# A change to a kernel

A Trainium2 kernel in raw Bass. Each change is traced through the code before it is run; then its result is given, and at the end why.

## The inputs

From the reference program:

~~~python
D_MODEL = 1024
BATCH = 1
SEQ = 512
DEPTH = 2
DEC_BATCH = 8
DEC_SEQ = 1
PAST_LEN = 2048
PAGE_SIZE = 128
MIX_HALF = D_MODEL // 2
SC_WIDTH = MIX_HALF
SC_K = 3
GLA_HEADS = 4
GLA_DV = MIX_HALF // GLA_HEADS
GLA_DK = GLA_DV // 2
GLA_RANK = 16
GLA_TAU = 16.0
GLA_CHUNK = 16
FOX_HEADS = 8
FOX_HD = MIX_HALF // FOX_HEADS
Q_BLOCK = 128
FOX_BIAS_LO = 3.0
FOX_BIAS_HI = 12.0
CF_WIDTH = MIX_HALF
CF_K = 31
D_FF = ((8 * D_MODEL + 3 * 256 - 1) // (3 * 256)) * 256
DN_ALPHA = (2 * DEPTH) ** 0.25
DN_BETA = (8 * DEPTH) ** -0.25
EPS = 1e-5
AB_SPLITS = (SC_WIDTH, SC_WIDTH, SC_WIDTH, GLA_HEADS * GLA_DK, GLA_HEADS * GLA_DK, GLA_HEADS * GLA_DV, GLA_HEADS * GLA_DV, GLA_RANK)
CD_SPLITS = (FOX_HEADS * FOX_HD, FOX_HEADS * FOX_HD, FOX_HEADS * FOX_HD, FOX_HEADS, CF_WIDTH, CF_WIDTH)
F32 = jnp.float32
kernel_name = 'hybrid_conv_gla_fox_conformer_step'
~~~

The reference program's inputs, by name, type and shape:

~~~text
x_prompt: float32 [1, 512, 1024]
x_sample: float32 [8, 1, 1024]
state_conv_a: float32 [8, 2, 512]
state_gla: float32 [8, 4, 64, 128]
cache_k: float32 [160, 128, 8, 64]
cache_v: float32 [160, 128, 8, 64]
cache_logf: float32 [160, 128, 8]
state_conv_d: float32 [8, 30, 512]
page_table: int32 [8, 16]
ab_w_in: float32 [1024, 3088]
ab_conv_w: float32 [3, 512]
gla_w_gate2: float32 [16, 256]
gla_b_gate: float32 [256]
gla_norm_g: float32 [128]
ab_w_out: float32 [1024, 1024]
cd_w_in: float32 [1024, 2568]
fox_b_f: float32 [8]
cf_conv_w: float32 [31, 512]
cf_conv_b: float32 [512]
cf_ln_g: float32 [512]
cf_ln_b: float32 [512]
cd_w_out: float32 [1024, 1024]
ffn_w_in: float32 [2, 1024, 5632]
ffn_w_out: float32 [2, 2816, 1024]
ln_g: float32 [2, 2, 1024]
ln_b: float32 [2, 2, 1024]
~~~

## The kernel

This version passes the check below. Parts that the changes do not touch are left out, as marked.

~~~python
from contextlib import ExitStack
import numpy as np
import concourse.bass as bass
from concourse import mybir
F32 = mybir.dt.float32
F32R = mybir.dt.float32r
BF16 = mybir.dt.bfloat16
I32 = mybir.dt.int32
ALU = mybir.AluOpType
ACT = mybir.ActivationFunctionType
AX = mybir.AxisListType.X
P = 128
D = 1024
KD = D // P
TP = 512
TS = 8
T = TP + TS
# ... lines 18 to 22 left out
KF = DFF // P
HALF_KF = KF // 2
ALPHA = float(4 ** 0.25)
EPS = 1e-5
GUESS = 3
CENTERED = (3, 4, 0, 5, 1, 6, 2, 7)
CENTERED_AT = {4: (0, 1, 2), 5: (3, 4), 6: (5, 6), 7: (7,)}
NEG = -1e30
GC = TP // P
# ... lines 32 to 37 stand in the diff
TILES_CD = 20
AB_V, AB_Q, AB_K, AB_CG, AB_HV, AB_BG, AB_G = 0, 4, 6, 8, 12, 16, 20
CD_Q, CD_K, CD_V, CD_GATE, CD_A = 0, 4, 8, 12, 16
_PARAMS = [("ln_g", 32), ("ln_b", 32), ("conv_a", 12), ("conv_d", 124), ("cf_b", 4), ("cf_g", 4), ("cf_lb", 4),
           ("b_gate", 2), ("norm_g", 1), ("b_f", 1), ("w_gate2", 256), ("w_r", 128), ("w_f", 320)]
PARAM_AT, _n = {}, 0
for _name, _w in _PARAMS:
    PARAM_AT[_name] = _n
    _n += _w
PARAM_COLS = _n
# ... lines 48 to 50 left out
def bass_hybrid_step(nc, A, O):
    with ExitStack() as ctx:
        base = (nc.sbuf_base + 31) // 32 * 32
        def at(name, shape, offset, dt=F32):
            return nc.alloc_sbuf_tensor_at(name, shape, dt, offset=base + offset)
        def sem(name):
            return ctx.enter_context(nc.semaphore(name))
        TB = T * 4
        x = at("x", [P, KD, T], 0)
        o_xs = KD * TB
        xh = at("xh", [P, KD, T], o_xs, F32R)
        xl = at("xl", [P, KD, T], o_xs + KD * TB, F32R)
        o_w = o_xs + 2 * KD * TB
# ... lines 64 to 76 left out
        par = keep("par", [P, PARAM_COLS])
# ... lines 78 to 84 left out
        conv_a_state = keep("conv_a_state", [P, 4, TS, 2])
        tap_t = at("tap_t", [P, 4 - DVE_TILES, TP], small[0])
        o_lf_pages = small[0]
# ... lines 88 to 97 left out
        assert base + small[0] <= nc.sbuf_usable_end, (base + small[0], nc.sbuf_usable_end)
        def par_of(name, w):
            return par[:, PARAM_AT[name]:PARAM_AT[name] + w]
# ... lines 101 to 110 left out
        assert base + small[0] <= nc.sbuf_usable_end, (base + small[0], nc.sbuf_usable_end)
# ... lines 112 to 118 left out
        kwtok = at("kwtok", [P, GC, 256], o_xs)
        gla_s = at("gla_s", [P, GC, 2, P], o_xs + 4096)
        sam_q = at("sam_q", [P, NB, 2, 32], o_xs + 8192)
        sam_copy = at("sam_copy", [P, 512], o_xs + 10240)
# ... lines 123 to 130 left out
        qk = [at("qk0", [P, 2, TP], o_lf_pages), at("qk1", [P, 2, TP], o_gate_t)]
        vsam = at("vsam", [NB, 512], o_rstd)
        pj2 = at("pj2", [P, TILES_CD, T], o_z)
        U_PAD = CF_TAPS - 1
        upad = at("upad", [P, 4, U_PAD + TP], o_z + CD_A * TB)
        o_k = o_z + TILES_CD * TB + 384
        assert 4 * (U_PAD + TP) * 4 <= 4 * TB + 384
        pages = at("pages", [P, 4, 4, 512], o_k)
        o_d = o_k + 32768
        lf_later = at("lf_later", [P, PAGES, 64], o_d)
        frow = [at(f"frow{i}", [40, T], o) for i, o in enumerate((o_gate_t, o_gate_t + TB, o_d + 8448, o_d + 8448 + TB,
                                                                  o_d + 8448 + 2 * TB))]
        squares_d = at("squares_d", [P, 4, T], o_k)
# ... lines 144 to 150 stand in the diff
        grow = at("grow", [P, 512], o_xs + 20480)
        hrow = at("hrow", [P, 512], o_xs + 22528)
        q_st = [at(f"q_st{i}", [P, 512], o) for i, o in enumerate((o_xs + 16384, o_gate_t))]
        v_st = [at(f"v_st{i}", [P, GC, P], o) for i, o in enumerate((o_xs + 18432, o_gate_t + TB))]
        k_st = [at("k_st0", [P, 512], o_xs + 28672), rstd]
        o_hsel = o_d + 8448 + 3968
        assert o_hsel + 4096 <= o_z + zone
        hsel = [at(f"hsel{i}", [P, 2, 512], o) for i, o in enumerate((o_xs + 24576, o_hsel))]
        score_rows = at("score_rows", [P, 512], o_d + 8448 + TB)
        v_rows = at("v_rows", [P, 512], o_xs + 30720)
        assert 30720 + 2048 <= 2 * KD * TB
        p_blocks = at("p_blocks", [P, 2, PAGES, 32], o_d + 4352)
        ps = ctx.enter_context(nc.psum_tensor("ps", [P, 8, 512], F32))
# ... lines 164 to 166 left out
        conv_d_in = sem("conv_d_in")
        w_landed = [sem(f"w_landed{i}") for i in range(RAW)]
        w_rounded = sem("w_rounded")
        w_rest = sem("w_rest")
        slot_used = sem("slot_used")
        x_hi = sem("x_hi")
        x_split = sem("x_split")
        acc_free = [sem(f"acc_free{i}") for i in range(2)]
        dve_own = sem("dve_own")
# ... lines 176 to 182 stand in the diff
        ln_added = sem("ln_added")
        ln_middle = sem("ln_middle")
        ln_squared = sem("ln_squared")
        ln_sum = sem("ln_sum")
        ln_centered = sem("ln_centered")
        ln_sq = sem("ln_sq")
        ln_var = sem("ln_var")
        ln_veps = sem("ln_veps")
        ln_std = sem("ln_std")
        ln_scaled = sem("ln_scaled")
        ln_out = sem("ln_out")
# ... lines 194 to 211 left out
        f_sum, f_pre, f_log, f_done, later_in, later_sum, decay_ready, rows_used, q_staged, ks_copied, kt_done, p_staged, v_masked = (
            sem(n) for n in ("f_sum", "f_pre", "f_log", "f_done", "later_in", "later_sum", "decay_ready", "rows_used", "q_staged", "ks_copied",
                          "kt_done", "p_staged", "v_masked"))
        fox_staged, s_ready, neg_max, exp_done, p_ready, p_turned, pt_copied, pv_done, o_evac = (
            sem(n) for n in ("fox_staged", "s_ready", "neg_max", "exp_done", "p_ready", "p_turned", "pt_copied", "pv_done", "o_evac"))
        self_in, self_sum = sem("self_in"), sem("self_sum")
        page_in = [sem(f"page_in{i}") for i in range(4)]
        lf_in = sem("lf_in")
# ... lines 220 to 226 stand in the diff
        for name, slots, tiles in (("ab_in", 24, 24), ("ab_out", 8, 8), ("f0_in", 44, 44), ("f0_out", 16, 8),
                                   ("cd_in", 20, 20), ("cd_out", 8, 8), ("f1_in", 44, 44), ("f1_out", 16, 8)):
            PH[name] = (s0, slots, t0, tiles)
            s0, t0 = s0 + slots, t0 + tiles
        SLOTS = s0
        BLOCKS = {"f0_out": HALF_KF, "f1_out": HALF_KF}
        def halves(ap):
            return ap.rearrange("p (h n) -> p h n", h=2)
        @block.sync
        def _(sp):
            for c in range(2):
                sp.dma_start(x[:, 4 * c:4 * c + 4, :], A["xt"][:, 4 * c:4 * c + 4, :]).then_inc(x_in, 16)
            sp.dma_start(par[:], A["params"]).then_inc(par_in, 16)
# ... lines 240 to 291 left out
            def values(b):
                for half in range(2):
                    page_slots(A["cache_v"], b * PAGES + 8 * half, [b * 4 + (32 + 2 * half), b * 4 + (33 + 2 * half)])
# ... lines 295 to 297 left out
            sp.dma_start(ext_d[:, :, :, 0:CF_TAPS - 1], A["conv_d_state"]).then_inc(conv_d_in, 16)
# ... lines 299 to 305 left out
            for c in range(4):
                sp.wait_ge(ln_out, 3 * KD + 4 + 2 * c + 2)
# ... lines 308 to 311 left out
        def _(act):
            own = [0]
            def link(ins):
                own[0] += 1
                ins.then_inc(act_own, 1)
                act.wait_ge(act_own, own[0])
# ... lines 318 to 365 left out
            def split_rows(src, k):
                nc.scalar.activation(xh[:, k, :], src, ACT.Copy).then_inc(x_hi, 1)
            def normalise_d():
                g, b = par_of("cf_g", 4), par_of("cf_lb", 4)
                base = LN_BASE[D_LN]
                for k in range(4):
                    act.wait_ge(ln_centered, base + k + 1)
                    nc.scalar.activation(squares_d[:, k, :], pj2[:, CD_GATE + k, :], ACT.Square).then_inc(ln_sq, 1)
                act.wait_ge(ln_veps, D_LN + 1)
                nc.scalar.activation(rstd[:], rstd[:], ACT.Sqrt, bias=eps_c[:, 0:1]).then_inc(ln_std, 1)
                for k in range(4):
# ... lines 377 to 382 stand in the diff
                    for i in CENTERED_AT.get(m, ()):
                        act.wait_ge(ln_centered, base + i + 1)
                        if i >= 2:
                            act.wait_ge(ln_added, 6 * of_d + i - 1)
                        nc.scalar.activation((gate_t if i == 0 else hid_t)[:], x[:, CENTERED[i], :], ACT.Square).then_inc(ln_sq, 1)
                return after_tile
            def product_and_squares(name, idx):
                after_tile = squares_of(idx)
                if name in BLOCKS:
# ... lines 392 to 394 left out
            def normalise_x(idx, split):
                at_g, at_b = (PARAM_AT[n] + 8 * LN_OF[idx] for n in ("ln_g", "ln_b"))
                base = LN_BASE[idx]
# ... lines 398 to 400 left out
                nc.scalar.activation(rstd[:], rstd[:], ACT.Sqrt, bias=eps_c[:, 0:1], scale=1.0 / D).then_inc(ln_std, 1)
                for k in range(KD + 1):
                    if k < KD:
                        act.wait_ge(ln_scaled, base + k + 1)
                        nc.scalar.activation(x[:, k, :], x[:, k, :], ACT.Identity, bias=par[:, at_b + k:at_b + k + 1],
                                             scale=par[:, at_g + k:at_g + k + 1]).then_inc(ln_out, 1)
                    if k > 0 and split:
                        act.wait_ge(ln_out, base + k)
                        split_rows(x[:, k - 1, :], k - 1)
# ... lines 410 to 427 left out
            for k in range(KD):
                act.wait_ge(x_in, 32)
                split_rows(x[:, k, :], k)
# ... lines 431 to 434 left out
            def linear_attention(i):
                if i == 0:
                    act.wait_ge(z_sum, 1)
                    for t in range(2):
                        last = nc.scalar.activation(halves(zpre[:, t, :]), ps[:, 4 + 2 * t:6 + 2 * t, 0:HT], ACT.Identity,
                                                    bias=par[:, PARAM_AT["b_gate"] + t:PARAM_AT["b_gate"] + t + 1])
# ... lines 441 to 443 left out
                    nc.scalar.activation(zexp[:], zexp[:], ACT.Ln, bias=1.0).then_inc(z_log, 1)
# ... lines 445 to 490 left out
            for k in range(4):
                split_rows(pj[:, AB_HV + k, :], k)
            for h in range(4):
                act.wait_ge(y_ab, h + 1)
                split_rows(gla_o[:, h, :], 4 + h)
# ... lines 496 to 500 left out
            def forget_gates():
                act.wait_ge(f_sum, 1)
                link(nc.scalar.activation(halves(frow[0][:]), ps[0:40, 4:6, 0:HT], ACT.Identity,
                                          bias=par[0:40, PARAM_AT["b_f"]:PARAM_AT["b_f"] + 1]))
                link(nc.scalar.activation(frow[1][:], frow[0][:], ACT.Abs))
                link(nc.scalar.activation(frow[1][:], frow[1][:], ACT.Exp, scale=-1.0))
                nc.scalar.activation(frow[2][:], frow[1][:], ACT.Ln, bias=1.0).then_inc(f_log, 1)
# ... lines 508 to 521 left out
            nc.scalar.activation(pj2[:, CD_GATE:CD_GATE + 4, :], pj2[:, CD_GATE:CD_GATE + 4, :], ACT.Sigmoid).then_inc(d_sig, 1)
            act.wait_ge(s_shifted, 1)
            nc.scalar.activation(s_all[:], s_all[:], ACT.Exp).then_inc(p_all, 1)
            def exps(i, u):
# ... lines 526 to 529 left out
                nc.scalar.activation(prob[:, u % 2, 0:P * (tt + 1)], ps[:, u % 2, 0:P * (tt + 1)], ACT.Exp,
                                     bias=tiny[:, u % 2:u % 2 + 1], accum_out=tiny[:, 2 + u % 2:3 + u % 2]).then_inc(exp_done, 1)
# ... lines 532 to 538 left out
            def stage(hp, at_):
                i, one = hp
                pair = i * 2 + one
                if at_ == 1:
                    nc.scalar.activation(q_st[one][:], pj2[:, bass.ds(pair, 1), 0:TP].rearrange("p o n -> p (o n)"),
                                         ACT.Copy, scale=64 ** -0.5)
                elif at_ == 0:
                    nc.scalar.activation(k_st[one][:, 0:TP], pj2[:, bass.ds(pair + CD_K, 1), 0:TP].rearrange("p o n -> p (o n)"),
# ... lines 547 to 554 left out
            act.wait_ge(v_tok, 2)
            with act.Fori(0, 2) as i:
                act.wait_ge(pv_done, i * 16 + 2)
                for part in range(5):
                    stage((i, 0), part)
                exps(i, 0)
                for u in range(16):
                    if u < 15:
                        exps(i, u + 1)
# ... lines 564 to 579 stand in the diff
            product("f1_in", gate_up("f1_in"))
            product_and_squares("f1_out", 4)
            normalise_x(4, False)
        @block.gpsimd
        def _(pool):
            def rest(n, j, b):
                pool.wait_ge(w_rounded, n + 1)
                nc.gpsimd.tensor_tensor(wl[:, j % SPLIT, 0:b * P], raw[:, j, 0:b * P],
                                        wh[:, j % SPLIT, 0:b * P].bitcast(F32), ALU.subtract).then_inc(w_rest, 1)
# ... lines 589 to 615 left out
            def hidden(name):
                m0 = 0 if name == "f0_in" else 22
                def tile(i, j):
                    if j % 2 == 1:
                        m = i * 2 + j // 2
                        pool.wait_ge(hid_hi, m0 + m + 1)
                        nc.gpsimd.tensor_tensor(hl[:, bass.ds(m, 1), :].rearrange("p o n -> p (o n)"), hid_t[:],
                                                hh[:, bass.ds(m, 1), :].rearrange("p o n -> p (o n)").bitcast(F32),
                                                ALU.subtract).then_inc(hid_split, 1)
                return tile
            def squares_added(name, idx):
                base, of_d = LN_BASE[idx], LN_OF[idx]
                def after_tile(m):
                    for i in CENTERED_AT.get(m, ()):
                        if 1 <= i < KD - 1:
                            pool.wait_ge(ln_sq, base + i + 1)
                            if i > 1:
                                pool.wait_ge(ln_added, 6 * of_d + i - 1)
                            nc.gpsimd.tensor_tensor(gate_t[:], gate_t[:], hid_t[:], ALU.add).then_inc(ln_added, 1)
# ... lines 635 to 638 left out
            def x_rest(lo):
                for k in range(KD):
                    pool.wait_ge(x_hi, lo + k + 1)
                    nc.gpsimd.tensor_tensor(xl[:, k, :], x[:, k, :], xh[:, k, :].bitcast(F32), ALU.subtract).then_inc(x_split, 1)
# ... lines 643 to 663 left out
            x_rest(3 * KD)
            product("cd_in")
            pool.wait_ge(acc_free[1], PH["cd_in"][2] // 2 + 10 + 1)
            pool.wait_ge(acc_free[0], PH["cd_in"][2] // 2 + 10 + 1)
            pool.dma_start(O["kt"], pj2[:, CD_K:CD_K + 4, :]).then_inc(out_sent, 16)
            pool.dma_start(O["vt"], pj2[:, CD_V:CD_V + 4, :]).then_inc(out_sent, 16)
            pool.wait_ge(f_done, 1)
            pool.dma_start(O["logf"], frow[2][0:8, :]).then_inc(logf_sent, 16)
            pool.wait_ge(u_ready, 1)
# ... lines 673 to 679 stand in the diff
                for t in range(DVE_TILES, 4):
                    nc.gpsimd.tensor_tensor(tap_t[:, t - DVE_TILES, :], upad[:, t, bass.ds(j, TP)],
                                            wd[:, t, bass.ds(j, 1)].to_broadcast([P, TP]), ALU.mult).then_inc(tap_product, 1)
                pool.wait_ge(tap_product, j * POOL_TILES)
# ... lines 684 to 692 stand in the diff
            squares_added("f1_out", 4)
        @block.tensor
        def _(pe):
            pe.sem_inc(slot_used, SPLIT)
            pe.sem_inc(p_turned, 2)
            pe.sem_inc(pv_done, 2)
            pe.sem_inc(pages_free, 4)
            pe.sem_inc(pv_all, 1)
# ... lines 701 to 706 left out
            def product(name, split=None, idx=None, behind_first=None, behind_tile=None, behind_body=None):
                s, slots, t, _ = PH[name]
                def body(i, first_slots=False, behind=None):
                    for j in range(4):
# ... lines 711 to 722 left out
                        else:
                            pe.wait_ge(acc_free[j % 2], t // 2 + i * 2 + j // 2 + 1)
                            out = [ps[:, 2 * (j % 2) + h, 0:HT] for h in range(2)]
                            for k in range(KD):
                                if first_slots and j == 0:
                                    pe.wait_ge(x_split, split + k + 1)
                                mm = three(out, j % 2, k, k, xh, xl, k == 0, k == KD - 1)
# ... lines 730 to 748 left out
                if idx is not None:
                    half = slots // 8
                    if start < half:
                        with pe.Fori(start, half) as i:
# ... lines 753 to 757 left out
                    start = half
                with pe.Fori(start, slots // 4) as i:
                    body(i)
            def sums(idx):
                j, base = LN_OF[idx], LN_BASE[idx]
                pe.wait_ge(ln_part, j + 1)
                nc.tensor.matmul(ps[:, 6, 0:HT], ones, rstd[:, 0:HT], start=True, stop=False)
                nc.tensor.matmul(ps[:, 7, 0:HT], ones, rstd[:, HT:T], start=True, stop=False)
                pe.wait_ge(ln_centered, base + KD)
                nc.tensor.matmul(ps[:, 6, 0:HT], ones, x[:, KD - 1, 0:HT], start=False, stop=True)
                nc.tensor.matmul(ps[:, 7, 0:HT], ones, x[:, KD - 1, HT:T], start=False, stop=True).then_inc(ln_sum, 1)
                pe.wait_ge(ln_added, 6 * j + 6)
                nc.tensor.matmul(ps[:, 4, 0:HT], ones, gate_t[:, 0:HT], start=True, stop=False)
                nc.tensor.matmul(ps[:, 5, 0:HT], ones, gate_t[:, HT:T], start=True, stop=False)
                pe.wait_ge(ln_sq, base + KD)
                nc.tensor.matmul(ps[:, 4, 0:HT], ones, hid_t[:, 0:HT], start=False, stop=True)
# ... lines 774 to 780 stand in the diff
                                              start=k == 0, stop=k == 3)
                mm.then_inc(ln_sum, 1)
                for k in range(4):
                    pe.wait_ge(ln_sq, base + k + 1)
                    for h in range(2):
                        mm = nc.tensor.matmul(ps[:, 6 + h, 0:HT], ones, squares_d[:, k, HT * h:HT * h + HT],
                                              start=k == 0, stop=k == 3)
                mm.then_inc(ln_var, 1)
            pe.wait_ge(par_in, 32)
            pe.wait_ge(x_in, 32)
            for h in range(2):
                for k in range(KD):
                    a = PARAM_AT["w_r"] + 16 * k
                    mm = nc.tensor.matmul(ps[0:16, 4 + h, 0:HT], par[:, a:a + 16], x[:, k, HT * h:HT * h + HT],
                                          start=k == 0, stop=k == KD - 1)
            mm.then_inc(r_sum, 1)
            def level_scores(l):
                half = P >> (l + 1)
# ... lines 799 to 801 left out
                for u in range(GC * 4):
# ... lines 803 to 806 left out
                    out = ps[:, bank, 64 * place:64 * place + 64].rearrange("p (n b) -> p n b", b=half)
                    mm = nc.tensor.matmul(out, rows, rows.rearrange("p (n b) -> p n b", b=2 * half)[:, :, half:],
# ... lines 809 to 820 left out
            def linear_attention(i):
                if i == 0:
                    pe.wait_ge(r_copied, 1)
                    for t in range(2):
                        for h in range(2):
                            a = PARAM_AT["w_gate2"] + P * t
                            mm = nc.tensor.matmul(ps[:, 4 + 2 * t + h, 0:HT], par[0:16, a:a + P], r_t[:, HT * h:HT * h + HT],
# ... lines 828 to 853 left out
            def sample_values(part):
                for b in range(4 * part, 4 * part + 4):
                    mm = nc.tensor.matmul(ps[:, b % 4, :], ident[0:NB, b:b + 1].to_broadcast([NB, P]), vsam[:],
# ... lines 857 to 906 left out
            for h in range(4):
# ... lines 908 to 910 left out
                mm = nc.tensor.matmul(ps[0:TS, 5, 16 + h:17 + h], rms_sq[:, h, TP:T], ones[:, 0:1], start=True, stop=True)
            mm.then_inc(rms_sum, 1)
            pe.wait_ge(rms_root, 1)
            for h in range(4):
                for c in range(GC):
                    at_ = GC * h + c
                    nc.tensor.matmul(ps[:, 4 + h, P * c:P * c + P], small_c[:, at_:at_ + 1].to_broadcast([P, P]), ident,
                                     start=True, stop=True)
                mm = nc.tensor.matmul(ps[:, 3, TS * h:TS * h + TS], small_c[0:TS, 16 + h:17 + h].to_broadcast([TS, P]),
                                      ident[0:TS, 0:TS], start=True, stop=True)
# ... lines 921 to 926 left out
            def forget_logits():
                for h in range(2):
                    for k in range(KD):
                        a = PARAM_AT["w_f"] + 40 * k
                        mm = nc.tensor.matmul(ps[0:40, 4 + h, 0:HT], par[:, a:a + 40], x[:, k, HT * h:HT * h + HT],
# ... lines 932 to 939 left out
            def key_slots(i, j, first):
# ... lines 941 to 959 left out
                if first and j == 1:
                    pe.wait_ge(later_in, 1)
                    for h in range(2):
# ... lines 963 to 967 left out
                        mm = nc.tensor.matmul(out.rearrange("p (g n) -> p g n", g=8), ones[0:8, :],
                                              small_b[0:8, None, :].to_broadcast([8, 8, 64]), start=False, stop=True)
# ... lines 970 to 974 left out
            for c in range(GC):
                for h in range(4):
                    mm = nc.tensor.transpose(ps[:, c, P * h:P * h + P], pj2[:, CD_V + h, P * c:P * c + P], ident)
# ... lines 978 to 1005 left out
            def outputs(i, u):
# ... lines 1007 to 1009 left out
                if u % 8 == 0:
                    pe.wait_ge(o_evac, i * 2 + (one + 1))
# ... lines 1012 to 1051 left out
        def _(dve):
            own = [0]
            V = nc.vector
            def link(ins):
                own[0] += 1
                ins.then_inc(dve_own, 1)
                dve.wait_ge(dve_own, own[0])
            for free in (acc_free[0], acc_free[1], hid_ready, o_evac):
# ... lines 1060 to 1070 left out
            def residual_and_center(name, idx):
                s, slots, t, tiles = PH[name]
                j, base = LN_OF[idx], LN_BASE[idx]
                done = 0
                for m in range(tiles):
                    dve.wait_ge(slot_used, SPLIT + s + (m + 1) * slots // tiles)
                    V.scalar_tensor_tensor(out=halves(x[:, m, :]), in0=halves(x[:, m, :]), scalar=ALPHA, in1=acc(m),
                                           op0=ALU.mult, op1=ALU.add).then_inc(acc_free[m % 2], 1)
                    if m > 0:
                        dve.wait_ge(acc_free[m % 2], (t + m) // 2 + 2)
                    if m == 1:
                        dve.wait_ge(acc_free[0], t // 2 + 2)
                        link(V.tensor_tensor(rstd[:], x[:, 0, :], x[:, 1, :], ALU.add))
                    elif m == 2:
                        V.tensor_tensor(rstd[:], rstd[:], x[:, 2, :], ALU.add).then_inc(ln_first, 1)
# ... lines 1086 to 1088 left out
                    if m >= 4:
                        first = done
                        while done < (3, 5, 7, 8)[m - 4]:
                            k = CENTERED[done]
                            V.scalar_tensor_tensor(out=halves(x[:, k, :]), in0=ps[:, 4:6, 0:HT], scalar=-1.0 / (P * GUESS),
                                                   in1=halves(x[:, k, :]), op0=ALU.mult, op1=ALU.add).then_inc(ln_centered, 1)
                            done += 1
                        if m < 7:
                            dve.wait_ge(ln_centered, base + done)
                            if m == 4:
                                link(V.tensor_tensor(rstd[:], x[:, CENTERED[0], :], x[:, CENTERED[1], :], ALU.add))
                                first = 2
                            for i in range(first, done):
                                last = V.tensor_tensor(rstd[:], rstd[:], x[:, CENTERED[i], :], ALU.add)
# ... lines 1103 to 1106 left out
            def normalise_x(idx):
                base = LN_BASE[idx]
                dve.wait_ge(ln_squared, LN_OF[idx] + 1)
                def center(k):
                    return V.scalar_tensor_tensor(out=halves(x[:, k, :]), in0=ps[:, 6:8, 0:HT], scalar=-1.0 / D,
                                                  in1=halves(x[:, k, :]), op0=ALU.mult, op1=ALU.add).then_inc(ln_middle, 1)
                center(0)
                dve.wait_ge(ln_var, idx + 1)
                V.scalar_tensor_tensor(out=halves(rstd[:]), in0=halves(rstd[:]), scalar=-1.0 / D, in1=ps[:, 4:6, 0:HT],
                                       op0=ALU.mult, op1=ALU.add).then_inc(ln_veps, 1)
# ... lines 1117 to 1124 left out
            def rest_rows(src, lo):
                for k in range(KD):
                    dve.wait_ge(x_hi, lo + k + 1)
                    V.tensor_tensor(xl[:, k, :], src(k), xh[:, k, :].bitcast(F32), ALU.subtract).then_inc(x_split, 1)
            def normalise_d():
                idx, n = D_LN, 4
                def src(k):
                    return pj2[:, CD_GATE + k, :]
                dve.wait_ge(ln_sum, idx + 1)
# ... lines 1134 to 1139 stand in the diff
                link(V.reciprocal(rstd[:], rstd[:]))
                dve.wait_ge(ln_centered, LN_BASE[idx] + n)
                for k in range(n):
                    V.tensor_tensor(src(k), src(k), rstd[:], ALU.mult).then_inc(ln_scaled, 1)
            def x_rows(k):
                return x[:, k, :]
            def hidden(name):
                s, _, _, _ = PH[name]
                m0 = 0 if name == "f0_in" else 22
# ... lines 1149 to 1158 left out
            rest_rows(x_rows, 0)
# ... lines 1160 to 1164 left out
            link(V.scalar_tensor_tensor(out=loga[:], in0=zpre[:], scalar=0.0, in1=zexp[:], op0=ALU.min, op1=ALU.subtract))
            V.tensor_scalar(loga[:], loga[:], 1.0 / 16.0, None, ALU.mult).then_inc(log_a, 1)
            dve.wait_ge(log_a, 1)
            for t in range(2):
                last = V.tensor_tensor_scan(gcum[:, t, :], scan_on, loga[:, t, 0:TP], 0.0, ALU.mult, ALU.add)
# ... lines 1170 to 1175 left out
            def level_diff(l):
                half = P >> (l + 1)
                g = gcum[:].rearrange("p t (n b) -> p (t n) b", b=2 * half)
                d = gdiff[:, l % 2].rearrange("p t (n b) -> p (t n) b", b=2 * half)
                mid = g[:, :, half - 1:half].to_broadcast([P, 2 * TP // (2 * half), half])
                V.tensor_tensor(d[:, :, half:], g[:, :, half:], mid, ALU.subtract)
                V.tensor_tensor(d[:, :, 0:half], mid, g[:, :, 0:half], ALU.subtract).then_inc(lv_diff, 1)
            def level_qk(l):
                half = P >> (l + 1)
                def by_block(ap):
                    return ap.rearrange("p t (n b) -> p t n b", b=2 * half)
# ... lines 1187 to 1191 left out
                V.tensor_tensor(o[:, :, :, half:], q[:, :, :, half:], d[:, :, :, half:], ALU.mult)
                V.tensor_tensor(o[:, :, :, 0:half], k[:, :, :, 0:half], d[:, :, :, 0:half], ALU.mult).then_inc(lv_qk, 1)
            def level_keep(l):
                half = P >> (l + 1)
# ... lines 1196 to 1198 left out
                out = attn[:].rearrange("p u (n b) -> p u n b", b=2 * half)[:, :, :, half:]
                mask = imask[:, None, 64 * l:64 * l + 64].to_broadcast([P, 16, 64]).rearrange("p u (n b) -> p u n b", b=half)
                bank = 4 + 2 * (l % 2)
                V.copy_predicated(out, mask, ps[:, bank:bank + 2, :].rearrange("p k (u n b) -> p (k u) n b", u=8, b=half))\
# ... lines 1203 to 1214 left out
            U, Y = AB_CG, AB_HV
            wa = par_of("conv_a", 12).rearrange("p (t j) -> p t j", j=3)
            def conv_a(part):
                if part == 0:
                    link(V.tensor_tensor(pj[:, U:U + 4, :], pj[:, U:U + 4, :], pj[:, Y:Y + 4, :], ALU.mult))
                elif part == 1:
                    for t in range(4):
                        last = V.tensor_scalar(pj[:, Y + t, :], pj[:, U + t, :], wa[:, t, 2:3], None, ALU.mult)
                    link(last)
                else:
                    s = part - 1
                    for t in range(4):
                        V.scalar_tensor_tensor(out=pj[:, Y + t, s:TP], in0=pj[:, U + t, 0:TP - s], scalar=wa[:, t, 2 - s:3 - s],
                                               in1=pj[:, Y + t, s:TP], op0=ALU.mult, op1=ALU.add)
                        last = V.scalar_tensor_tensor(out=pj[:, Y + t, TP:T], in0=conv_a_state[:, t, :, 2 - s],
                                                      scalar=wa[:, t, 2 - s:3 - s], in1=pj[:, Y + t, TP:T],
                                                      op0=ALU.mult, op1=ALU.add)
                    link(last)
            for i in range(2, 6):
# ... lines 1234 to 1242 left out
                if i == 3:
                    dve.wait_ge(sam_decay, 1)
                    V.tensor_tensor(gla_s0[:], gla_s0[:],
                                    tiny[:].rearrange("p (a b) -> p b a", a=2)[:, :, :, None].to_broadcast([P, NB, 2, P]),
# ... lines 1247 to 1252 left out
                if i == 4:
                    dve.wait_ge(lv_qk, LEVELS)
                    V.tensor_tensor(gdiff[:, 0].rearrange("p t (n b) -> p (t n) b", b=P),
                                    g4[:, :, P - 1:P].to_broadcast([P, 8, P]), g4, ALU.subtract).then_inc(kw_diff, 1)
# ... lines 1257 to 1259 left out
            for part in range(2):
# ... lines 1261 to 1263 left out
                V.copy_predicated(attn[:].rearrange("p (h u) t -> p h u t", h=2)[:, :, 4 * part:4 * part + 4, :],
                                  imask[:, None, None, 64 * LEVELS:64 * LEVELS + P].to_broadcast([P, 2, 4, P]),
                                  ps[:, bank:bank + 2, :].rearrange("p k (u t) -> p k u t", u=4)).then_inc(lv_kept, 1)
            link(V.memset(sam_q[:], 0.0))
            for b in range(NB):
                dve.wait_ge(vb_sum, b // 4 + 1)
                for h2 in range(2):
                    r = slice(64 * h2, 64 * h2 + 64)
                    last = V.tensor_tensor(gla_kv[r, b], ps[r, b % 4, :].rearrange("p (a c v) -> p a c v", a=2, c=2)[:, :, h2, :],
                                           pj[r, AB_K:AB_K + 2, TP + b:TP + b + 1].to_broadcast([64, 2, P]), ALU.mult)
                if b % 4 == 3:
                    last.then_inc(vb_used, 1)
            for c in range(GC):
# ... lines 1277 to 1279 left out
                for hp in range(2):
                    for h2 in range(2):
# ... lines 1282 to 1285 left out
                        else:
                            last = V.scalar_tensor_tensor(out=gla_s[r, c, hp, :], in0=gla_s[r, c - 1, hp, :],
                                                          scalar=gdiff[r, 1, hp, P * c + P - 1:P * c + P], in1=src,
                                                          op0=ALU.mult, op1=ALU.add)
# ... lines 1290 to 1296 left out
            link(V.tensor_tensor(gla_s0[:], gla_s0[:], gla_kv[:], ALU.add))
# ... lines 1298 to 1301 left out
            V.tensor_copy(conv_a_state[:, :, :, 1], pj[:, U:U + 4, TP:T]).then_inc(conv_a_ready, 1)
            dve.wait_ge(rms_sum, 1)
            V.tensor_scalar(small_c[:, 0:16], ps[:, 5, 0:16], 1.0 / P, EPS, ALU.mult, ALU.add)
            V.tensor_scalar(small_c[0:TS, 16:20], ps[0:TS, 5, 16:20], 1.0 / P, EPS, ALU.mult, ALU.add).then_inc(rms_eps, 1)
# ... lines 1306 to 1309 left out
            for k in range(4):
                dve.wait_ge(x_hi, KD + k + 1)
                V.tensor_tensor(xl[:, k, :], pj[:, AB_HV + k, :], xh[:, k, :].bitcast(F32), ALU.subtract).then_inc(x_split, 1)
            dve.wait_ge(rms_cast, 1)
            V.scalar_tensor_tensor(out=gla_o[:, :, TP:T], in0=gla_o[:, :, TP:T], scalar=par_of("norm_g", 1),
                                   in1=ps[:, 3, 0:4 * TS].rearrange("p (h b) -> p h b", h=4), op0=ALU.mult, op1=ALU.mult)
            for h in range(4):
                V.scalar_tensor_tensor(out=gla_o[:, h, 0:TP], in0=gla_o[:, h, 0:TP], scalar=par_of("norm_g", 1), in1=ps[:, 4 + h, :],
                                       op0=ALU.mult, op1=ALU.mult).then_inc(y_ab, 1)
            for h in range(4):
                dve.wait_ge(x_hi, KD + 5 + h)
                V.tensor_tensor(xl[:, 4 + h, :], gla_o[:, h, :], xh[:, 4 + h, :].bitcast(F32), ALU.subtract).then_inc(x_split, 1)
# ... lines 1322 to 1330 left out
            for g in range(PAGES - 3, -1, -1):
                link(V.tensor_tensor(lf_later[:, g, :], lf_later[:, g + 1, :], lfp[:, g + 1, :], ALU.add))
            copy_tiles("cd_in", pj2, 0, 4)
            for j in range(2):
                dve.wait_ge(acc_free[j], PH["cd_in"][2] // 2 + 2 + 1)
            for h2 in range(2):
                r = slice(64 * h2, 64 * h2 + 64)
                last = V.tensor_scalar(qblk[r, :, :, h2], pj2[r, CD_Q:CD_Q + 4, TP:T], 64 ** -0.5, None, ALU.mult)
# ... lines 1339 to 1347 left out
            link(V.tensor_scalar(t4, e, 1.0, None, ALU.add))
            link(V.scalar_tensor_tensor(out=t5, in0=t4, scalar=-1.0, in1=e, op0=ALU.add, op1=ALU.subtract))
            link(V.reciprocal(t4, t4))
            link(V.tensor_tensor(t5, t5, t4, ALU.mult))
            link(V.tensor_tensor(t5, t5, lf, ALU.subtract))
            link(V.scalar_tensor_tensor(out=lf, in0=z, scalar=0.0, in1=t5, op0=ALU.min, op1=ALU.add))
            dve.sem_inc(f_done, 1)
            link(V.tensor_tensor(small_b[0:8, :].rearrange("p (b h) -> p b h", h=8),
                                 lf[0:8, TP:T][:, :, None].to_broadcast([8, NB, 8]),
                                 ident[0:8, None, 0:8].to_broadcast([8, NB, 8]), ALU.mult))
            dve.sem_inc(later_in, 1)
            link(V.memset(t4[:, 0:TP], 1.0))
            V.tensor_tensor_scan(t5[:, 0:TP], t4[:, 0:TP], lf[:, 0:TP], 0.0, ALU.mult, ALU.add).then_inc(f_done, 1)
            def add_decay(b):
                dve.wait_ge(kt_done, b + 1)
                one = bass.ds(b, 1)
                V.tensor_tensor(s_all[:, one, :, 0:PAGES].rearrange("p o h (s g) -> p (o h) s g", s=4),
                                ps[:, 6, :].rearrange("p (s g c) -> p c s g", s=4, g=4)[:, 0:8],
                                decay[:, one].rearrange("p o h (s g) -> p (o h) s g", s=4), ALU.add).then_inc(s_ready_all, 1)
            def tiles_and_keys(i, first=False, last=False):
                for j in range(4):
                    copy_tile("cd_in", pj2, i * 4 + j, j)
# ... lines 1370 to 1386 left out
            V.tensor_tensor(small_a[:].rearrange("p (a b c) -> p a b c", a=4, b=NB), qblk[:],
                            pj2[:, CD_K:CD_K + 4, TP:T][:, :, :, None].to_broadcast([P, 4, NB, 2]), ALU.mult).then_inc(self_in, 1)
# ... lines 1389 to 1400 left out
            V.tensor_reduce(small_a[:], sa, AX, ALU.max).then_inc(m_turned, 1)
            link(V.memset(p_blocks[:], 0.0))
            dve.wait_ge(m_turned, 2)
            link(V.tensor_reduce(small_c[0:64, 0:1], ps[0:64, 5, 0:P], AX, ALU.max))
            V.tensor_scalar(small_b[0:64, :], ident[0:64, 0:64], small_c[0:64, 0:1], None, ALU.mult).then_inc(m_diag, 1)
            dve.wait_ge(m_cast, 1)
            V.tensor_tensor(sa, sa, ps[:, 6, 0:64][:, :, None].to_broadcast([P, 64, PAGES + 1]), ALU.subtract).then_inc(s_shifted, 1)
            dve.wait_ge(d_sig, 1)
            U = CD_GATE
            wd = par_of("conv_d", 4 * CF_TAPS).rearrange("p (t j) -> p t j", j=CF_TAPS)
            link(V.tensor_tensor(pj2[:, U:U + 4, :], pj2[:, U:U + 4, :], pj2[:, CD_A:CD_A + 4, :], ALU.mult))
            V.memset(upad[:, :, 0:U_PAD], 0.0)
# ... lines 1413 to 1419 stand in the diff
            link(V.reciprocal(small_d[:], ps[:, 7, 0:64]))
            dve.wait_ge(v_tok, 2)
            def unit_max(i, u):
                tt = u % 4
                dve.wait_ge(s_ready, i * 16 + (u + 1))
                V.tensor_reduce(tiny[:, u % 2:u % 2 + 1], ps[:, u % 2, 0:P * (tt + 1)], AX, ALU.max, negate=True).then_inc(neg_max, 1)
            def evacuate(i, one):
                dve.wait_ge(pv_done, i * 16 + (8 * one + 10))
                V.tensor_copy(pj2[:, bass.ds(i * 2 + one, 1), 0:TP].rearrange("p o n -> p (o n)"), ps[:, 4, :]).then_inc(o_evac, 1)
# ... lines 1429 to 1432 left out
            TAPS = (CF_TAPS - 1) // 2
            o0 = own[0]
            with dve.Fori(0, 2) as i:
# ... lines 1436 to 1438 left out
                for u in range(16):
# ... lines 1440 to 1447 left out
                    if u > 0:
                        j = i * TAPS + u
                        dve.wait_ge(d_tap, DVE_TILES * u + i * (DVE_TILES * TAPS))
                        for t in range(DVE_TILES):
                            V.scalar_tensor_tensor(out=pj2[:, U + t, 0:TP], in0=upad[:, t, bass.ds(j, TP)],
                                                   scalar=wd[:, t, bass.ds(j, 1)], in1=pj2[:, U + t, 0:TP],
                                                   op0=ALU.mult, op1=ALU.add).then_inc(d_tap, 1)
                    if tt == 3:
                        b = u // 4
                        dve.wait_ge(pages_free, i * 16 + (4 * b + 40))
                        dve.wait_ge(pv_all, i * 4 + (b + 1))
                        V.tensor_tensor(v_rows[:].rearrange("p (h d) -> p h d", h=8),
                                        ps[:, 5 + 2 * (b % 2), :].rearrange("p (h d) -> p h d", h=8),
                                        pick[:, :, None].to_broadcast([P, 8, 64]), ALU.mult).then_inc(v_masked, 1)
                        if b < 2:
                            stage_p(i, b + 2)
                    if u == 8:
# ... lines 1465 to 1474 stand in the diff
                r = slice(64 * h2, 64 * h2 + 64)
                def of(ap):
                    return ap.rearrange("p (b a c) -> p a b c", b=NB, a=4)[:, :, :, h2]
                past = ps[r, 6, 0:32].rearrange("p (b a) -> p a b", a=4)
                acc_o = small_a[r, 0:32].rearrange("p (a b) -> p a b", a=4)
                link(V.tensor_tensor(acc_o, of(ps[r, 6, 64:128]), pj2[r, CD_V:CD_V + 4, TP:T], ALU.mult))
                link(V.tensor_tensor(acc_o, acc_o, past, ALU.add))
# ... lines 1482 to 1488 stand in the diff
            residual_and_center("f1_out", 4)
            normalise_x(4)
D_LN = 2
LN_BASE = [0, 8, 16, 20, 28]
LN_OF = [0, 1, None, 2, 3]
NEXT = {"ab_in": "ab_out", "ab_out": "f0_in", "f0_in": "f0_out", "f0_out": "cd_in", "cd_in": "cd_out",
        "cd_out": "f1_in", "f1_in": "f1_out", "f1_out": None}
OUT_AB = 4
OUT_CD = 8
_OUTS = {
    "y": (P, KD, T), "conv_a_p": (P, 4, 2), "conv_a_s": (P, 4, TS, 2), "gla_p": (P, 2, P), "gla_s": (P, NB, 2, P),
    "kt": (P, 4, T), "vt": (P, 4, T), "logf": (8, T), "conv_d_p": (P, 4, 30), "conv_d_s": (P, 4, TS, 30),
# ... lines 1501 to 1507 left out
def _constants():
# ... lines 1509 to 1520 left out
    for l in range(LEVELS):
        half = P >> (l + 1)
        t = i[(i % (2 * half)) >= half]
        s = i[:, None]
        m[:, 64 * l:64 * l + 64] = (s // (2 * half) == t // (2 * half)) & (s % (2 * half) < half)
    m[:, 64 * LEVELS:] = np.eye(P)
    return c, m
def kernel(x_prompt, x_sample, state_conv_a, state_gla, cache_k, cache_v, cache_logf, state_conv_d, page_table,
# ... lines 1529 to 1550 left out
    par = np.zeros((P, PARAM_COLS), np.float32)
    def put(name, a, rows=slice(0, P)):
        a = np.asarray(a)
        a = a.reshape(a.shape[0], -1)
        par[rows, PARAM_AT[name]:PARAM_AT[name] + a.shape[1]] = a
# ... lines 1556 to 1559 left out
    put("cf_b", _chunks(arr(cf_conv_b)))
# ... lines 1561 to 1572 left out
    arrays["params"] = par
    arrays["consts"], arrays["imask"] = _constants()
    arrays["table"] = arr(page_table).astype(np.int32).reshape(1, -1)
    arrays["conv_a_state"] = arr(state_conv_a).reshape(TS, 2, 4, P).transpose(3, 2, 0, 1)
    arrays["conv_d_state"] = arr(state_conv_d).reshape(TS, 30, 4, P).transpose(3, 2, 0, 1)
# ... lines 1578 to 1603 left out
    return (y[None, :TP], y[TP:, None], conv_a_p, conv_a_s, gla_p, gla_s,
            heads(kt[:TP], (1, TP)), heads(kt[TP:], (TS, 1)), heads(vt[:TP], (1, TP)), heads(vt[TP:], (TS, 1)),
            np.ascontiguousarray(lf[None, :TP]), np.ascontiguousarray(lf[TP:, None]), conv_d_p, conv_d_s)
~~~

## The check

Each version is built for the chip and then run in the instruction-level simulator with its race detector on. The run must end, and the outputs must be finite and agree with the reference within bounds. A version can fail by a data race, a semaphore race, a deadlock, NaN or inf, wrong values, a read of memory that it has not written, or a refusal by the build. The simulator fills memory that was never written with NaN and refuses most reads of bytes that still belong to an earlier tile.

## Change 1, to the kernel above

~~~diff
--- before.py
+++ after.py
@@ -32,6 +32,7 @@
 LEVELS = 7
 CF_TAPS = 31
 DVE_TILES = 3
+D_SAMPLE_STEPS = 8
 RAW = 4
 SPLIT = 2
 TILES_AB = 24
@@ -144,7 +145,7 @@
         s_all = at("s_all", [P, NB, 8, PAGES + 1], o_k + 32768)
         decay = at("decay", [P, NB, 8, PAGES], o_k + 32768 + 4352)
         ext_d = at("ext_d", [P, 4, TS, 31], o_k + 32768 + 8448)
-        prod_d = at("prod_d", [P, 4, TS, 31], o_xs + 8192)
+        prod_d = at("prod_d", [P, 4, TS, 31], o_lf_pages)
         vtok2 = at("vtok2", [P, GC, 512], o_xs)
         prob = at("prob", [P, 2, 512], o_xs + 8192)
         prob_t = at("prob_t", [P, 2, 512], o_xs + 12288)
@@ -176,7 +177,6 @@
         act_own = sem("act_own")
         pool_own = sem("pool_own")
         setup = sem("setup")
-        ln_in = sem("ln_in")
         ln_first = sem("ln_first")
         ln_guess = sem("ln_guess")
         ln_part = sem("ln_part")
@@ -220,7 +220,7 @@
         pages_free = sem("pages_free")
         s_ready_all, m_turned, m_diag, m_cast, s_shifted, p_all, l_part, l_sum, pv_all, self_cast = (
             sem(n) for n in ("s_ready_all", "m_turned", "m_diag", "m_cast", "s_shifted", "p_all", "l_part", "l_sum", "pv_all", "self_cast"))
-        d_sig, u_ready, d_tap, tap_product, pool_tap, d_u, y_cd = (sem(n) for n in ("d_sig", "u_ready", "d_tap", "tap_product", "pool_tap", "d_u", "y_cd"))
+        d_sig, u_ready, d_tap, tap_product, pool_tap, d_sampled, y_cd = (sem(n) for n in ("d_sig", "u_ready", "d_tap", "tap_product", "pool_tap", "d_sampled", "y_cd"))
         block = ctx.enter_context(nc.Block())
         PH = {}
         s0 = t0 = 0
@@ -377,6 +377,9 @@
                     act.wait_ge(ln_scaled, base + k + 1)
                     nc.scalar.activation(pj2[:, CD_GATE + k, :], pj2[:, CD_GATE + k, :], ACT.Silu,
                                          bias=b[:, k:k + 1], scale=g[:, k:k + 1]).then_inc(ln_out, 1)
+                for k in range(4):
+                    act.wait_ge(ln_out, base + k + 1)
+                    split_rows(pj2[:, CD_GATE + k, :], 4 + k)
             def squares_of(idx):
                 base, of_d = LN_BASE[idx], LN_OF[idx]
                 def after_tile(m):
@@ -564,16 +567,10 @@
                     pt_copy(i, u)
                     if u < 5:
                         stage((i, 1), u)
-            act.wait_ge(d_u, 1)
-            act.wait_ge(pool_tap, CF_TAPS * (4 - DVE_TILES))
+            act.wait_ge(y_cd, 1)
             for k in range(4):
-                nc.scalar.activation(pj2[:, CD_GATE + k, :], pj2[:, CD_GATE + k, :], ACT.Identity,
-                                     bias=par[:, PARAM_AT["cf_b"] + k:PARAM_AT["cf_b"] + k + 1]).then_inc(ln_in, 1)
+                split_rows(pj2[:, k, :], k)
             normalise_d()
-            act.wait_ge(ln_out, 2 * KD + 4)
-            act.wait_ge(y_cd, 1)
-            for k in range(KD):
-                split_rows(pj2[:, k if k < 4 else CD_GATE + k - 4, :], k)
             product_and_squares("cd_out", 3)
             normalise_x(3, True)
             act.wait_ge(out_sent, 16 * OUT_CD)
@@ -673,7 +670,8 @@
             wd = par_of("conv_d", 4 * CF_TAPS).rearrange("p (t j) -> p t j", j=CF_TAPS)
             POOL_TILES = 4 - DVE_TILES
             for t in range(DVE_TILES, 4):
-                nc.gpsimd.tensor_scalar(pj2[:, CD_GATE + t, 0:TP], upad[:, t, 0:TP], wd[:, t, 0:1], None, ALU.mult)\
+                nc.gpsimd.tensor_scalar(pj2[:, CD_GATE + t, 0:TP], upad[:, t, 0:TP], wd[:, t, 0:1],
+                                        par_of("cf_b", 4)[:, t:t + 1], ALU.mult, ALU.add)\
                     .then_inc(pool_tap, 1)
             with pool.Fori(1, CF_TAPS) as j:
                 pool.wait_ge(pool_tap, j * POOL_TILES)
@@ -684,9 +682,25 @@
                 for t in range(DVE_TILES, 4):
                     nc.gpsimd.tensor_tensor(pj2[:, CD_GATE + t, 0:TP], pj2[:, CD_GATE + t, 0:TP], tap_t[:, t - DVE_TILES, :],
                                             ALU.add).then_inc(pool_tap, 1)
-            pool.wait_ge(d_u, 1)
+            U = CD_GATE
+            pool.wait_ge(conv_d_in, 16)
+            pool.wait_ge(pool_tap, CF_TAPS * POOL_TILES)
+            nc.gpsimd.tensor_copy(ext_d[:, :, :, CF_TAPS - 1], pj2[:, U:U + 4, TP:T]).then_inc(d_sampled, 1)
+            pool.wait_ge(d_sampled, 1)
             pool.dma_start(O["conv_d_p"], upad[:, :, TP:TP + CF_TAPS - 1]).then_inc(out_sent, 16)
             pool.dma_start(O["conv_d_s"], ext_d[:, :, :, 1:CF_TAPS]).then_inc(out_sent, 16)
+            nc.gpsimd.tensor_tensor(prod_d[:], ext_d[:], wd[:, :, None, :].to_broadcast([P, 4, TS, CF_TAPS]), ALU.mult)\
+                .then_inc(d_sampled, 1)
+            n, step = CF_TAPS, 2
+            while n > 1:
+                half = n // 2
+                pool.wait_ge(d_sampled, step)
+                nc.gpsimd.tensor_tensor(prod_d[:, :, :, 0:half], prod_d[:, :, :, 0:half], prod_d[:, :, :, n - half:n], ALU.add)\
+                    .then_inc(d_sampled, 1)
+                n, step = n - half, step + 1
+            pool.wait_ge(d_sampled, step)
+            nc.gpsimd.tensor_tensor(pj2[:, U:U + 4, TP:T], prod_d[:, :, :, 0], par_of("cf_b", 4)[:, :, None].to_broadcast([P, 4, TS]),
+                                    ALU.add).then_inc(d_sampled, 1)
             squares_added("cd_out", 3)
             x_rest(5 * KD)
             product("f1_in", hidden("f1_in"))
@@ -774,7 +788,10 @@
                 nc.tensor.matmul(ps[:, 5, 0:HT], ones, hid_t[:, HT:T], start=False, stop=True).then_inc(ln_var, 1)
             def sums_d():
                 base = LN_BASE[D_LN]
-                pe.wait_ge(ln_in, 4)
+                pe.wait_ge(d_tap, CF_TAPS * DVE_TILES)
+                pe.wait_ge(pool_tap, CF_TAPS * (4 - DVE_TILES))
+                pe.wait_ge(d_sampled, D_SAMPLE_STEPS)
+                pe.wait_ge(o_evac, 4 + 1)
                 for h in range(2):
                     for k in range(4):
                         mm = nc.tensor.matmul(ps[:, 4 + h, 0:HT], ones, pj2[:, CD_GATE + k, HT * h:HT * h + HT],
@@ -1134,6 +1151,9 @@
                 for k in range(n):
                     V.scalar_tensor_tensor(out=halves(src(k)), in0=ps[:, 4:6, 0:HT], scalar=-1.0 / (P * n),
                                            in1=halves(src(k)), op0=ALU.mult, op1=ALU.add).then_inc(ln_centered, 1)
+                for k in range(4):
+                    dve.wait_ge(x_hi, 4 * KD + k + 1)
+                    V.tensor_tensor(xl[:, k, :], pj2[:, k, :], xh[:, k, :].bitcast(F32), ALU.subtract).then_inc(x_split, 1)
                 dve.wait_ge(ln_var, idx + 1)
                 V.tensor_scalar(halves(rstd[:]), ps[:, 6:8, 0:HT], 1.0 / (P * n), None, ALU.mult).then_inc(ln_veps, 1)
                 dve.wait_ge(ln_std, idx + 1)
@@ -1413,7 +1433,8 @@
             link(V.tensor_copy(upad[:, :, U_PAD:U_PAD + TP], pj2[:, U:U + 4, 0:TP]))
             dve.sem_inc(u_ready, 1)
             for t in range(DVE_TILES):
-                V.tensor_scalar(pj2[:, U + t, 0:TP], upad[:, t, 0:TP], wd[:, t, 0:1], None, ALU.mult).then_inc(d_tap, 1)
+                V.tensor_scalar(pj2[:, U + t, 0:TP], upad[:, t, 0:TP], wd[:, t, 0:1], par_of("cf_b", 4)[:, t:t + 1],
+                                ALU.mult, ALU.add).then_inc(d_tap, 1)
             dve.wait_ge(p_all, 1)
             V.tensor_reduce(small_c[:], sa, AX, ALU.add).then_inc(l_part, 1)
             dve.wait_ge(l_sum, 1)
@@ -1465,10 +1486,6 @@
                         evacuate(i, 0)
                 evacuate(i, 1)
             own[0] += 32
-            dve.wait_ge(conv_d_in, 16)
-            link(V.tensor_copy(ext_d[:, :, :, CF_TAPS - 1], pj2[:, U:U + 4, TP:T]))
-            link(V.tensor_tensor(prod_d[:], ext_d[:], wd[:, :, None, :].to_broadcast([P, 4, TS, CF_TAPS]), ALU.mult))
-            V.tensor_reduce(pj2[:, U:U + 4, TP:T], prod_d[:], AX, ALU.add).then_inc(d_u, 1)
             dve.wait_ge(self_cast, 1)
             dve.wait_ge(pv_all, NB + 1)
             for h2 in range(2):
@@ -1482,7 +1499,9 @@
                 last = V.tensor_tensor(pj2[r, CD_Q:CD_Q + 4, TP:T], acc_o, of(small_d[r, :]), ALU.mult)
             last.then_inc(y_cd, 1)
             normalise_d()
-            rest_rows(lambda k: pj2[:, k if k < 4 else CD_GATE + k - 4, :], 4 * KD)
+            for k in range(4):
+                dve.wait_ge(x_hi, 4 * KD + 5 + k)
+                V.tensor_tensor(xl[:, 4 + k, :], pj2[:, CD_GATE + k, :], xh[:, 4 + k, :].bitcast(F32), ALU.subtract).then_inc(x_split, 1)
             residual_and_center("cd_out", 3)
             normalise_x(3)
             hidden("f1_in")
~~~

### Trace

1. The diff, in order.
   - A constant `D_SAMPLE_STEPS = 8` is added.
   - `prod_d` moves from `o_xs + 8192` to `o_lf_pages`.
   - `ln_in` and `d_u` go; `d_sampled` comes.
   - ACT `normalise_d` gains four splits into `xh[4..7]` after the four Silus.
   - ACT loses the bias pass and the waits on `d_u` and `pool_tap`. It waits on `y_cd`, splits `pj2[0..3]`, then normalises.
   - Pool folds `cf_b` into its first tap and takes over the sample convolution (`ext_d`, `prod_d`, `pj2[.., TP:T]`).
   - PE `sums_d` waits on `d_tap`, `pool_tap`, `d_sampled` and `o_evac`.
   - DVE splits `xl[0..3]` inside `normalise_d`, adds `cf_b` in its first taps, loses the sample block, and splits `xl[4..7]` afterwards.

2. Bytes of `prod_d`. It needs 4*8*31*4 = 3968 bytes at `o_lf_pages`. `qk0` at the same offset takes 2*512*4 = 4096, so the extent is already in use. Who else lives there while it is live? `tap_t` (1*512*4 = 2048) is Pool's own. `qk0` belongs to the gated-attention stage, and any forget-gate pages there are read long before `u_ready`. The left-out lines 88 to 97 and 112 to 118 could place other names, but none is printed. The old place lay on `prob`, which is live in the attention loop; the new one does not.

3. Can Pool's multiply overwrite `tap_t` while the last tap reads it? The last reader increments `pool_tap`. The count is 1 for the first tap plus 30 trips of the loop, 31 in all. `pool.wait_ge(pool_tap, CF_TAPS * POOL_TILES)` waits for 31, so the reader has completed. The Trainium skill on GPSIMD says that consecutive Pool instructions do not order the cores; this semaphore wait is the kind of ordering it asks for.

4. Pool's chain, by hand. The copy into column 30 gives `d_sampled` 1, and the wait for 1 follows. The multiply gives 2. With n=31, half=15, step=2: wait 2, add columns 16..30 to 0..14, value 3, n=16. Half 8: wait 3, value 4, n=8. Half 4: value 5, n=4. Half 2: value 6, n=2. Half 1: wait 6, value 7, n=1, step=7. The final bias add waits 7 and gives 8, which is `D_SAMPLE_STEPS`. For n=31, column 15 is left alone and kept in the next round, so the sum is complete. Input and output ranges of each add are identical or disjoint.

5. Sources of the chain. `ext_d` columns 0..29 come from the sync DMA, and `pool.wait_ge(conv_d_in, 16)` waits for its full count. Column 30 comes from `pj2[:, U:U+4, TP:T]`, whose DVE product is linked before `dve.sem_inc(u_ready, 1)`, on which Pool already waited. `ext_d` overlaps `frow[2]` and `score_rows`. Does column 30 now get written too early? The DMA already writes between those bytes, and Pool comes after its completion, so whatever guards the DMA guards the column. The guard itself is in left-out sync lines. Both output DMAs follow `d_sampled` 1, and later Pool steps only read `ext_d`.

6. Pool now runs beside the DVE taps. DVE writes `pj2[:, U + t, 0:TP]`; Pool writes `pj2[:, U:U + 4, TP:T]`. Columns 0..511 and 512..519 are disjoint. All operands are SBUF fp32, and two fp32 pointer scalars share a dtype, as the Trainium skill on scalar operands requires. No PSUM operand reaches Pool.

7. Bias values. Tiles 0..2 start as x*w0 + b on DVE and tile 3 on Pool; later taps accumulate. Samples receive b once, in the last add. Each output gets `cf_b` exactly once, as with the removed ACT pass.

8. `sums_d` counts. `d_tap` gets 3 at the start and 3 for each u=1..15 in two trips: 3 + 90 = 93 = 31*3. `pool_tap` reaches 31. `o_evac` starts at 1 (the `for free in` line) and gains four evacuations, giving 5 = `4 + 1`. Every target is the maximum.

9. Is a PSUM reader left unguarded, since PE no longer follows `d_u` through ACT? Bank 4 is read by `evacuate`, covered by `o_evac` 5. Bank 5 is read for `v_rows` at b=0 and b=2, the last at u=11; the DVE evacuation behind `o_evac` 5 and the taps at u=15 come later on a strict FIFO, and the later `v_masked` consumption is PE's own. Bank 6 is read by DVE in the block ending with `y_cd`. PE writes banks 6 and 7 only after `ln_sq` base+1, which ACT emits after `y_cd`. So all four banks are closed.

10. Could this deadlock? PE needs Pool's chain, which needs only taps and `conv_d_in`. ACT waits on `y_cd`, which DVE gives after `pv_all` and `self_cast`, as before. DVE's new wait `x_hi` 4*KD+1..4 is met by the four ACT splits issued before ACT's `normalise_d`. ACT then squares after `ln_centered`, which DVE emits before those waits. PE emits `ln_var` after the squares. No cycle appears.

11. Does the early split touch live aliases? `xh[0..3]` covers o_xs..8320: `vtok2` and the first bytes of `prob`. `xl[0..3]` covers 16640..24960: `q_st0`, `v_st0`, `grow`, `hrow` and the start of `hsel0`. These are operands of the attention. `y_cd` follows `evacuate(1, 1)`, which waits for the final `pv_done`, and `pv_all` NB+1, so these reads are behind. `squares_d` over `pages` comes behind the same wait.

12. Counts of the second half. ACT waits `ln_out` 16+k+1 after the four Silus; `LN_BASE[2]` is 16. Its splits make `x_hi` 4*KD+5..8, matching DVE's `4 * KD + 5 + k`. `x_split` still rises by eight in the order k=0..7, so PE's per-row waits stay paired, and Pool's `x_rest(5 * KD)` keeps its base. The removed links leave `own` consistent, as it is counted as the code is emitted.

13. Does `split_rows(pj2[:, k, :], k)` see finished data? Prompt columns come from the evacuations, sample columns from the linked `acc_o` steps and the `last` multiply that carries `y_cd`. DVE is FIFO, and the linked waits after the final evacuation stand between. The xl subtraction follows through `x_hi`.

14. Weighing. No count fails and no operand is illegal. The riskiest new access is PE's early write to banks 4 and 5 without the ACT step; `pe.wait_ge(o_evac, 4 + 1)` together with `d_tap` 93 closes it. The remaining doubt is unseen aliasing at `o_lf_pages`. The forecast is a pass.

Verdict before the run: it passes the check (chance of passing: 85 in 100).

### Result

The version passed the check.

## Why change 1 passed

A near version failed with a data race:

~~~text
PsumBankConflict: PSUM bank conflict (core 0): DVE READ(ps) and the earlier PE WRITE(ps) both use PSUM bank 4, partitions 0-31, and nothing orders them: the earlier instruction is PE instruction #6971 and engine DVE is only synchronized with PE instructions through #6963.
Prior Instruction I-8485 :  PE Matmult out=[dt.float32@ps_set+2048:[[4096, 128], [1, 260]]] in=[dt.float32@pj2_98_set+7800:[[10400, 128], [1, 260]], dt.float32@con_56_set+128:[[1032, 128], [1, 128]]] start_tensor_calc=False stop_tensor_calc=True tile_size=(128, 128) tile_position=(0, 0) 
[cut]
~~~

From that version to this one:

~~~diff
--- before.py
+++ after.py
@@ -178,5 +178,4 @@
         pool_own = sem("pool_own")
         setup = sem("setup")
-        ln_in = sem("ln_in")
         ln_first = sem("ln_first")
         ln_guess = sem("ln_guess")
@@ -793,4 +792,5 @@
                 pe.wait_ge(pool_tap, CF_TAPS * (4 - DVE_TILES))
                 pe.wait_ge(d_sampled, D_SAMPLE_STEPS)
+                pe.wait_ge(o_evac, 4 + 1)
                 for h in range(2):
                     for k in range(4):
~~~

The easiest place to break was PE's first write in `sums_d`: `nc.tensor.matmul(ps[:, 4 + h, 0:HT], ones, ...)` goes to banks 4 and 5. Bank 4 is also what `evacuate` reads, through `ps[:, 4, :]`. The kernel before the change was safe because `d_u` came after `evacuate(i, 1)` on DVE, and ACT's bias pass waited on `d_u` before raising `ln_in`, on which PE waited. The change removes that path.

The `d_tap` wait does not replace it. Count 93 is reached by the taps at u=15, which DVE issues before the last `evacuate(i, 1)`. The line that closes the gap is `pe.wait_ge(o_evac, 4 + 1)`: one initial increment plus four evacuations make 5.

The near version lacks that line. Its message names a PE write at `ps_set+2048`, which is 4*512 elements, so bank 4. The write reads `pj2` at 7800 = 15*520, which is tile `CD_GATE + 3`, so it belongs to `sums_d`. The DVE read is cut from the message; it is likely the last evacuation.

The rule is in the message: two engines on one PSUM bank need an order. The Trainium skill's PSUM page says the same of bank × quadrant and reports a hardware error on trn2. The passing run settles nothing about the chip.

The trace in hindsight. The forecast was right. Step 9 decided it: bank 4 "is read by `evacuate`, covered by `o_evac` 5", and step 8's count of 1 + 4 = 5 holds.



Steps 2 and 5 rested partly on left-out lines: the other names at `o_lf_pages`, and the guard of the DMA into `ext_d`. The pass settles both doubts for the simulated run. The recounts agree: `d_tap` 3 + 90 = 93, `pool_tap` 31, `d_sampled` 8. Step 14 pairs `o_evac` with `d_tap` 93; for bank 4, only the first orders the last evacuation.

To carry over. When a change removes a pass on another engine that stood between a PSUM read and the next matmul into that bank, list every read of the bank and find the wait that now orders the last one. A count reached earlier in the reader's program order does not cover a read issued after it.
